# A change to a kernel

A Trainium2 kernel in raw Bass. Each change is traced through the code before it is run; then its result is given, and at the end why.

## The inputs

From the reference program:

~~~python
D_MODEL = 1024
BATCH = 1
SEQ = 1024
DEPTH = 2
DEC_BATCH = 8
DEC_SEQ = 8
PAST_LEN = 256
PAGE_SIZE = 128
N_A = DEPTH // 2
N_B = DEPTH - N_A
RET_HEADS = 8
RET_DK = D_MODEL // RET_HEADS
RET_DV = 2 * RET_DK
RET_QK_W = RET_HEADS * RET_DK
RET_V_W = RET_HEADS * RET_DV
RET_IN_W = 2 * RET_QK_W + 2 * RET_V_W
RET_CHUNK = 128
ROPE_BASE = 10000.0
SB_HEADS = 16
SB_DH = D_MODEL // SB_HEADS
SB_W = SB_HEADS * SB_DH
SB_IN_W = 2 * SB_W
SB_QBLOCK = 128
SB_BIAS_INIT = -6.0
EPS = 1e-6
kernel_name = "yoco_retention_stickbreaking_step"
F32 = jnp.float32
_drawn_inputs = setup_inputs
def setup_inputs(seed: int = 0) -> dict:
    key = jax.random.key(seed)
    ks = jax.random.split(key, 24)
    n_pages = PAST_LEN // PAGE_SIZE
    n_used = DEC_BATCH * n_pages
    n_pool = n_used + max(n_used // 4, 1)
    nrm = jax.random.normal
    page_table = jax.random.permutation(ks[0], n_pool)[:n_used].reshape(DEC_BATCH, n_pages).astype(jnp.int32)
    return {
        "x_prompt": nrm(ks[1], (BATCH, SEQ, D_MODEL), F32),
        "x_sample": nrm(ks[2], (DEC_BATCH, DEC_SEQ, D_MODEL), F32),
        "state_ret": 0.1 * nrm(ks[3], (N_A, DEC_BATCH, RET_HEADS, RET_DK, RET_DV), F32),
        "cache_k": nrm(ks[4], (n_pool, PAGE_SIZE, SB_HEADS, SB_DH), F32),
        "cache_v": nrm(ks[5], (n_pool, PAGE_SIZE, SB_HEADS, SB_DH), F32),
        "page_table": page_table,
        "c_prompt": nrm(ks[6], (BATCH, D_MODEL), F32),
        "c_sample": nrm(ks[7], (DEC_BATCH, D_MODEL), F32),
        "ada_w": nrm(ks[8], (DEPTH, D_MODEL, 3 * D_MODEL), F32) * D_MODEL ** -0.5,
        "ada_b": 0.01 * nrm(ks[9], (DEPTH, 3 * D_MODEL), F32),
        "norm_g": 1.0 + 0.05 * nrm(ks[10], (DEPTH, D_MODEL), F32),
        "ret_w_in": nrm(ks[11], (N_A, D_MODEL, RET_IN_W), F32) * D_MODEL ** -0.5,
        "ret_norm_g": 1.0 + 0.05 * nrm(ks[12], (N_A, RET_V_W), F32),
        "ret_w_out": nrm(ks[13], (N_A, RET_V_W, D_MODEL), F32) * RET_V_W ** -0.5,
        "kv_norm_g": 1.0 + 0.05 * nrm(ks[14], (D_MODEL,), F32),
        "w_kv": nrm(ks[15], (D_MODEL, 2 * SB_W), F32) * D_MODEL ** -0.5,
        "sb_q_g": 1.0 + 0.05 * nrm(ks[16], (N_B, SB_DH), F32),
        "sb_k_g": 1.0 + 0.05 * nrm(ks[17], (SB_DH,), F32),
        "sb_w_in": nrm(ks[18], (N_B, D_MODEL, SB_IN_W), F32) * D_MODEL ** -0.5,
        "sb_w_out": nrm(ks[19], (N_B, SB_W, D_MODEL), F32) * SB_W ** -0.5,
        "sb_bias": SB_BIAS_INIT + 0.5 * nrm(ks[20], (N_B, SB_HEADS), F32),
    }
def setup_inputs(seed=0):
    import zlib
    import numpy as np
    out = dict(_drawn_inputs(seed))
    spreads = {}
    factors = {'ret_norm_g': 2.675, 'sb_q_g': 42.999, 'sb_bias': 5.026}
    for name, (base, spread) in spreads.items():
        noise = np.random.default_rng([zlib.crc32(name.encode()), seed]).standard_normal(out[name].shape)
        drawn = base * np.exp(spread * noise) if base else spread * noise
        out[name] = __import__('jax').numpy.asarray(drawn.astype(out[name].dtype))
    for name, factor in factors.items():
        out[name] = (out[name] * factor).astype(out[name].dtype)
    return out
~~~

## The kernel

This version passes the check below. Parts that the changes do not touch are left out, as marked.

~~~python
import math
from contextlib import ExitStack
import concourse.bass as bass
from concourse import mybir
from concourse.alu_op_type import AluOpType as ALU
ACT = mybir.ActivationFunctionType
AX = mybir.AxisListType
F32 = mybir.dt.float32
F32R = mybir.dt.float32r
I32 = mybir.dt.int32
P = 128
D = 1024
KD = D // P
SEQ = 1024
NPT = SEQ // P
NT = NPT + 1
DB, DS = 8, 8
NS = DB * DS
# ... lines 19 to 22 left out
H = 8
DK, DV = 128, 256
AH = 16
# ... lines 26 to 31 left out
        def sem(name):
            made.append(nc.alloc_semaphore(f"{prefix}_{name}"))
            return made[-1]
# ... lines 35 to 62 left out
        at = nc.sbuf_base
# ... lines 64 to 84 left out
        first = FirstWeights(nc, "ao", t_in["sb_w_out"][0], KD)
# ... lines 86 to 91 left out
        def sb(name, shape, dt=F32):
            return ctx.enter_context(nc.sbuf_tensor(name, shape, dt))
# ... lines 94 to 96 left out
        gate_at = nc.sbuf_base
        self.gate = sb("gate", [NC, 2, D])
        self.parts = nc.alloc_sbuf_tensor_at("kq_parts", [P, 2, NB // P, P], F32R, offset=gate_at)
        self.take = nc.alloc_sbuf_tensor_at("pa_take", [P, 4, NB], F32, offset=gate_at)
# ... lines 101 to 117 left out
        at = -(-nc.sbuf_base // 32) * 32
# ... lines 119 to 124 left out
    QKV = 2 * DK + DV
    def __init__(self, nc, loaded):
        QKV = self.QKV
        self.loaded = loaded
        self.at = at = at_top(nc, 2 * KD * (QKV + DV) * 4)
# ... lines 130 to 141 left out
def opening(nc, t_in, ps, h, head):
    ctx = ExitStack()
    with ctx:
        def sb(name, shape, dt=F32):
            return ctx.enter_context(nc.sbuf_tensor(f"op_{name}", shape, dt))
        sem = semaphores(nc, ctx, "op")
# ... lines 148 to 156 left out
        bias = sb("bias", [P, NB])
# ... lines 158 to 165 left out
        def bank(name, n=1):
            return ctx.enter_context(nc.psum_tensor(f"op_{name}", [P, n, NB], F32))
# ... lines 168 to 173 left out
        squared, rooted, inverted, scaled, turned, taken = (sem("squared"), sem("rooted"), sem("inverted"), sem("scaled"),
# ... lines 175 to 260 left out
        def _(dve):
# ... lines 262 to 277 left out
            def take(t):
                r = rows(t)
                dve.wait_ge(turned, t + 1)
                for n in range(2):
                    src = tr[:, 2 * (t % 2) + n, :].rearrange("p (k c) -> p k c", c=P)[:, :, 0:r]
                    dst = h.raw[:, 4 * n:4 * n + 4, t * P:t * P + r] if t < NPT else h.raw_s[:, 4 * n:4 * n + 4, :]
                    nc.vector.tensor_copy(dst, src).then_inc(taken, 1)
# ... lines 285 to 310 left out
def tile_preparation(nc, ps, sem, sets, x, xn, full, squares, small, tr, proj, xn_free, h_free):
# ... lines 312 to 321 left out
    def act_slot(act, n, s):
# ... lines 323 to 331 left out
        if n == 0 and s in unrated:
# ... lines 333 to 337 left out
            nc.scalar.activation(root[0:r, s:s + 1], ss[0:r, s:s + 1], ACT.Sqrt, scale=1.0 / D,
                                 bias=ps.eps[0:r]).then_inc(rooted, 1)
# ... lines 340 to 386 left out
def product(nc, dst, h_hi, h_lo, w_hi, w_lo, t, before=None):
# ... lines 388 to 423 left out
def retention_heads(nc, t_in, t_out, ps, h_in, w_of, first, ahead, block, sem):
    ctx = ExitStack()
    with ctx:
        def sb(name, shape, dt=F32):
            return ctx.enter_context(nc.sbuf_tensor(f"rt_{name}", shape, dt))
        h_hi, h_lo, h_raw, h_raw_s = h_in.hi, h_in.lo, h_in.raw, h_in.raw_s
        R = 2
        CR = 10
        QKV = 2 * DK + DV
# ... lines 433 to 436 left out
        state = sb("state", [P, DV])
# ... lines 438 to 450 left out
        rot = sb("rot", [P, R, 2, DK])
        k_hi = sb("k_hi", [P, R, DK], F32R)
        k_lo = sb("k_lo", [P, R, DK], F32R)
# ... lines 454 to 456 left out
        v_hi = sb("v_hi", [P, R, DV], F32R)
        v_lo, v = overlaid(nc, ctx, "rt_v_lo", "rt_v", [P, R, DV])
        q_hi = sb("q_hi", [P, R, P], F32R)
        q_lo = sb("q_lo", [P, R, P], F32R)
        qk_t = sb("qk_t", [P, R, 2, P])
        q_diag = sb("q_diag", [P, DB, NS])
        assert nc.sbuf_base >= ahead.gates_at, (nc.sbuf_base, ahead.gates_at)
        probs_hi = sb("probs_hi", [P, P], F32R)
        probs_lo, probs = overlaid(nc, ctx, "rt_probs_lo", "rt_probs", [P, P])
        state_hi = sb("state_hi", [P, DV], F32R)
        state_lo = sb("state_lo", [P, DV], F32R)
# ... lines 468 to 478 left out
        def bank(name, n=1):
            return ctx.enter_context(nc.psum_tensor(f"rt_{name}", [P, n, NB], F32))
        acc, acc_g = ahead.acc, bank("acc_g", 2)
        tr, sc, out, st = bank("tr"), bank("sc"), bank("out"), bank("st")
        consts = sem("consts")
# ... lines 484 to 486 left out
        taken, taken_g, rotated, turned = sem("taken"), sem("taken_g"), sem("rotated"), sem("turned")
        turned_out, scored, masked, attended = sem("turned_out"), sem("scored"), sem("masked"), sem("attended")
# ... lines 489 to 496 stand in the diff
        first_made, first_hi, first_lo = sem("first_made"), sem("first_hi"), sem("first_lo")
# ... lines 498 to 505 left out
        PARTS = NPT // 2
# ... lines 507 to 512 stand in the diff
        TURN_ORDER = [0, 1, NPT // 2, 2, 3]
# ... lines 514 to 582 left out
        def _(pool):
# ... lines 584 to 613 stand in the diff
        def _(pe):
            pe.sem_inc(projected, CR)
            pe.sem_inc(projected_g, 1)
            pe.sem_inc(attended, CR)
            pe.sem_inc(gate_made, 1)
            def turn(h, t):
                pe.wait_ge(rotated, after(h, t))
# ... lines 621 to 626 left out
            def score(h, t):
                r = rows(t)
                pe.wait_ge(turned_out, after(h, t))
                pe.wait_ge(masked, freed(h, t, 1))
                if t == 0:
# ... lines 632 to 642 stand in the diff
                        for c in range(4):
                            b, tokens = 4 * (c % 2) + 2 * (c // 2) + i, slice(32 * (c % 2), 32 * (c % 2) + 32)
# ... lines 645 to 669 stand in the diff
                        for g in range(4):
                            dst = (acc[:, 0], st[:, 0], acc[:, 1], tr[:, 0])[g]
                            part = slice(32 * g, 32 * (g + 1))
                            last = nc.tensor.matmul(dst[:, i * DV:(i + 1) * DV], k_own[part, i, :], v[part, t % R, :],
                                                    start=i == 0, stop=True, skip_group_check=True, tile_position=(32 * g, 0))
                last.then_inc(attended, 1)
# ... lines 676 to 697 left out
            def gate_part(h):
                pe.wait_ge(ada_loaded, (h + 1) * 16)
                pe.wait_ge(cond_s, h + 1)
                pe.wait_ge(masked, after(h, NPT))
                for c in range(4):
# ... lines 703 to 711 stand in the diff
                m = TURN_ORDER[n]
                if n == 0:
                    pe.wait_ge(new_ready, h + (CR + 1))
                else:
                    pe.wait_ge(o_out, h * TURNS + (n + 1))
                for t in range(2 * m, min(2 * m + 2, NT)):
                    pe.wait_ge(rated, after(h, t))
# ... lines 719 to 721 left out
                last.then_inc(o_turned, 1)
# ... lines 723 to 729 stand in the diff
                    def before(k, t=t):
# ... lines 731 to 738 left out
                    else:
                        product(nc, acc[:, t % 2, 0:QKV], h_hi, h_lo, w_hi, w_lo, t, before).then_inc(projected, 1)
                    if t:
                        turn(h, t - 1)
                    elif not first:
# ... lines 744 to 750 stand in the diff
                    else:
# ... lines 752 to 769 left out
            for k in range(first.KT):
                if k == 3:
                    turn_o(H - 1, TURNS - 1)
                a = ahead.a_raw[:, 0, k, :] if k < ahead.own else o_t[:, k - ahead.own, 0:P]
                nc.tensor.matmul(acc[:, 0, :], a, first.raw[:, k, :], start=k == 0, stop=k == first.KT - 1).then_inc(first_made, 1)
        @block.scalar
        def _(act):
            act.sem_inc(taken, CR)
            act.sem_inc(raw_taken, CR)
# ... lines 779 to 785 stand in the diff
                    src = acc[:, t % 2, :]
                else:
                    act.wait_ge(merged, h + 1)
                    src = qkv_s
                act.wait_ge(rotated, freed(h, t, R))
                act.wait_ge(attended, freed(h, t, R))
                nc.scalar.copy(v[0:r, t % R, :], src[0:r, 2 * DK:QKV])
# ... lines 793 to 805 stand in the diff
                if t == NPT:
# ... lines 807 to 813 stand in the diff
                r, src = rows(t), out[0:rows(t), 0, 0:DV]
                if t < NPT:
                    act.wait_ge(attended, after(h, t))
# ... lines 817 to 827 left out
            def split_g(h, q):
                act.wait_ge(g_loaded, (h + 1) * 16)
                nc.scalar.copy(g_hi[:, 4 * q:4 * q + 4, :], g_raw[:, 4 * q:4 * q + 4, :]).then_inc(g_hi_s, 1)
            def head(h, last, opens=False):
                for t in range(NT):
                    if t >= 3:
                        take_o(h, t - 3)
# ... lines 835 to 842 stand in the diff
                        split_samples()
                for t in range(NT):
                    if t < 3:
                        take_o(h, NT + t - 3)
                    if t == 3:
                        act.wait_ge(inverted, h + 1)
                        act.wait_ge(o_taken, after(h, NPT))
                        nc.scalar.activation(root[:], ss[:], ACT.Sqrt, scale=1.0 / DV, bias=ps.eps[:]).then_inc(rooted, 1)
# ... lines 851 to 857 stand in the diff
# ... lines 858 to 876 left out
            def fill_x(part, k):
                cols = slice(part * 2 * P, (part + 1) * 2 * P)
                nc.scalar.activation(h_raw[:, k, cols], h_raw[:, k, cols], ACT.Identity, scale=ps.gain[:, 0, k, 0:1],
                                     bias=ps.shift[:, 0, k, 0:1]).then_inc(h_full, 1)
# ... lines 881 to 900 left out
        def _(dve):
# ... lines 902 to 930 left out
            dve.sem_inc(own, own_n.up())
# ... lines 932 to 934 left out
            def gate_part(h):
                dve.wait_ge(gate_made, h + 2)
                for c in range(4):
# ... lines 938 to 944 stand in the diff
                dve.wait_ge(rotated, freed(h, t, 1))
                dve.wait_ge(own, own_n.now())
                halves = raw[0:r, t % R].rearrange("p n (a c) -> p n a c", a=2)
                table = sin[0:r, t].rearrange("p (a c) -> p a c", a=2)
                nc.vector.tensor_tensor(by_cos[0:r], raw[0:r, t % R], cos[0:r, t].unsqueeze(1).to_broadcast([r, 2, DK]), ALU.mult)
                for a in range(2):
                    last = nc.vector.tensor_tensor(by_sin[0:r, :, a * 64:(a + 1) * 64], halves[:, :, 1 - a, :],
                                                   table[:, a, :].unsqueeze(1).to_broadcast([r, 2, 64]), ALU.mult)
# ... lines 953 to 968 stand in the diff
                dve.wait_ge(rotated, after(h, NPT))
                for g in range(4):
                    part, b = slice(32 * (g % 2), 32 * (g % 2) + 32), 4 * (g % 2) + 2 * (g // 2)
                    last = nc.vector.tensor_tensor(k_own[32 * g:32 * (g + 1)], rot[part, NPT % R, 1, :].unsqueeze(1).to_broadcast([32, 2, DK]),
                                                   own_rows[part, b:b + 2].unsqueeze(2).to_broadcast([32, 2, DK]), ALU.mult)
                last.then_inc(k_own_s, 1)
            def join(h):
                dve.wait_ge(attended, after(h, NPT))
# ... lines 977 to 979 left out
            def update(h, t, opens):
                decay = tables[:, 0 if t < NPT else 1, 2, bass.ds(h, 1)]
                dve.wait_ge(attended, after(h, t))
# ... lines 983 to 995 stand in the diff
                    join(h)
                    for n, src in enumerate((acc[:, 0], acc[:, 1], st[:, 0], tr[:, 0])):
# ... lines 998 to 1002 left out
                    nc.vector.tensor_scalar(old[:], old[:], decay, None, ALU.mult).then_inc(new_ready, 1)
                    dve.sem_inc(state_ready, 1)
            def steps(h, s, opens):
# ... lines 1006 to 1012 stand in the diff
                nc.vector.tensor_tensor(w_lo[:, part, :], w_raw[:, part, :], w_hi[:, part, :].bitcast(F32),
                                        ALU.subtract).then_inc(w_lo_s, 1)
            def split_g(h, q):
                dve.wait_ge(g_hi_s, h * 2 + (q + 1))
                part = slice(4 * q, 4 * q + 4)
                nc.vector.tensor_tensor(g_lo[:, part, :], g_raw[:, part, :], g_hi[:, part, :].bitcast(F32),
                                        ALU.subtract).then_inc(g_lo_s, 1)
# ... lines 1020 to 1053 left out
            def head(h, last, opens=False):
                for t in range(NT):
# ... lines 1056 to 1058 left out
                    if t == NPT:
                        dve.wait_ge(projected, after(h, t))
                        dve.wait_ge(taken, h * NT + CR)
                        nc.vector.tensor_copy(qkv_s[:], acc[0:NS, t % 2, :]).then_inc(own, own_n.up())
                        dve.wait_ge(own, own_n.now())
                        nc.vector.tensor_tensor(qkv_s[:], qkv_s[:], acc[NS:P, t % 2, :], ALU.add).then_inc(merged, 1)
# ... lines 1065 to 1071 stand in the diff
                        split_samples()
                for t in range(NT):
                    if t:
                        steps(h, NT + t, opens)
# ... lines 1076 to 1119 left out
    def __init__(self, u, heads, c0, n, first, last, b=None):
        self.u, self.heads, self.c0, self.n, self.first, self.last, self.b = u, heads, c0, n, first, last, b
        self.scans = max(1, len(heads))
        self.wide = n * self.scans
        self.closes = heads[-1:] != (0,)
# ... lines 1125 to 1132 left out
        def sb(name, shape, dt=F32):
            nonlocal at
            made = nc.alloc_sbuf_tensor_at(f"sa_{name}", shape, dt, offset=at)
            at += -(-4 * math.prod(shape[1:]) // 32) * 32
            return made
# ... lines 1138 to 1144 left out
        self.bias = sb("bias", [P, 2])
# ... lines 1146 to 1161 left out
class PairBuffers:
    def __init__(self, nc):
        self.at = at = -(-nc.sbuf_base // 32) * 32
        def sb(name, shape, dt=F32):
            nonlocal at
            made = nc.alloc_sbuf_tensor_at(f"pa_{name}", shape, dt, offset=at)
            at += -(-4 * math.prod(shape[1:]) // 32) * 32
            return made
        self.parts = nc.alloc_sbuf_tensor_at("kq_parts_q", [P, 2, 2, NB // P, P], F32R, offset=at)
        self.k_t = sb("k_t0", [P, 2, SEQ], F32R)
        self.q_hi = sb("q_hi0", [P, 2, SEQ], F32R)
# ... lines 1173 to 1179 stand in the diff
        self.g_out = sb("g_out", [P, 2, NB])
        self.end = at
HEAD_LOADS = 12
def load_heads(sp, ps, pair, k_t, q_hi, q_lo, signal):
# ... lines 1184 to 1197 left out
        self.at = pairs.at
# ... lines 1199 to 1204 left out
        at = pairs.gates_at + SEQ * 4
# ... lines 1206 to 1208 left out
        at = pairs.queries_at + KD * SEQ * 4
# ... lines 1210 to 1216 left out
def attention(nc, t_in, t_out, ps, proj, first, sa, held, pairs, kq_stored, ctx, sem):
    with ctx:
        def sb(name, shape, dt=F32):
            return ctx.enter_context(nc.sbuf_tensor(f"pa_{name}", shape, dt))
        PAIRS = AH // 2
        UNITS = PAIRS * NPT
# ... lines 1223 to 1225 left out
        pieces = []
# ... lines 1227 to 1232 left out
        HALF = len(pieces) // 2
        at = HALF + 13 - 9
# ... lines 1235 to 1239 left out
        NPC = len(pieces)
# ... lines 1241 to 1243 left out
        ends = [max(p for p in range(NPC) if pieces[p].u == u) for u in range(UNITS)]
        def sums_done(p):
            return len([n for n in range(p + 1) if pieces[n].closes])
# ... lines 1247 to 1258 left out
        def keys_written(p):
            return [(in_small(p), hh, key_column(p), key_column(p) + pieces[p].n) for hh in pieces[p].heads]
        def last_reader(p):
            if pieces[p].b is not None:
# ... lines 1263 to 1269 stand in the diff
        head_rows, bias = pairs.head_rows, pairs.bias
        w_t = sb("w_t", [P, WR, NB])
        v2 = sb("v2", [P, 2, NPT, 2 * DH])
        k_t = [pairs.k_t, sb("k_t1", [P, 2, SEQ], F32R)]
        q_hi = [pairs.q_hi, sb("q_hi1", [P, 2, SEQ], F32R)]
        q_lo = [pairs.q_lo, sb("q_lo1", [P, 2, SEQ], F32R)]
        take_after = sb("take", [P, TR - 4, NB])
# ... lines 1277 to 1280 left out
        def after(p):
            return after_small if in_small(p) else after_key
        def take(p):
            return ps.take[:, p % TR] if p % TR < 4 else take_after[:, p % TR - 4]
        def bank(name, n=1):
            return ctx.enter_context(nc.psum_tensor(f"pa_{name}", [P, n, NB], F32))
# ... lines 1287 to 1361 left out
        def wait_taken(engine, p):
            if on_vector(p):
# ... lines 1364 to 1369 stand in the diff
            for n, count in enumerate(KQ_STORES):
# ... lines 1371 to 1373 left out
        def _(sp):
# ... lines 1375 to 1408 left out
            def load_values(b):
                if b >= RING:
                    sp.wait_ge(attended, sums_done(sample_at[b - RING]))
# ... lines 1412 to 1415 left out
            load_g(0)
# ... lines 1417 to 1423 stand in the diff
                at = pieces[p]
# ... lines 1425 to 1497 left out
        def _(pe):
# ... lines 1499 to 1543 left out
            def turn_w(p):
                n = pieces[p].wide
                pe.wait_ge(weighed, p + 1)
                wait_turning(pe, "weights", p)
                dst = turning("weights", p)
                for b in range(n // P):
                    last = nc.tensor.transpose(dst[:, b * P:(b + 1) * P], take(p)[:, b * P:(b + 1) * P], ps.ident[:])
                if pieces[p].b is not None:
                    last = nc.tensor.transpose(dst[0:NS, NPG * P:(NPG + 1) * P], take(p)[:, PAST:NK], ps.ident[:])
                last.then_inc(w_turned, 1)
            def attend(p):
                at = pieces[p]
                wait_taken(pe, p)
# ... lines 1557 to 1564 stand in the diff
                if at.first and at.u % 4 == 0 and at.u >= NPT:
                    pe.wait_ge(out_taken, at.u // 4 - 1)
                if at.u % NPT == 0 and at.first:
                    pe.wait_ge(loaded["v"][pair % 2], 16 * (pair // 2 + 1))
                blocks = at.n // P
                for b in range(blocks):
                    for hh in range(2):
                        values = v2[:, pair % 2, at.c0 // P + b, hh * DH:(hh + 1) * DH]
                        if len(at.heads) == 2:
                            weights = w_t[:, p % WR, (hh * blocks + b) * P:(hh * blocks + b + 1) * P]
                        else:
                            weights = w_t[:, (p - 1 + hh) % WR, b * P:(b + 1) * P]
                        last = nc.tensor.matmul(out[hh * DH:(hh + 1) * DH, at.u // 4 % 2, t % 4 * P:(t % 4 + 1) * P], values,
                                                weights, start=at.first and b == 0, stop=at.last and b == blocks - 1,
                                                tile_position=(0, hh * DH))
                last.then_inc(attended, 1)
# ... lines 1581 to 1623 left out
            for p in range(NPC):
# ... lines 1625 to 1629 left out
                    turn_pages(*page_slots[p])
# ... lines 1631 to 1647 stand in the diff
            pe.wait_ge(sticks, NPC)
# ... lines 1649 to 1748 left out
        def _(dve):
# ... lines 1750 to 1819 left out
            def gate(u):
                pair, t = where(u)
                dve.wait_ge(attended, sums_done(ends[u]))
                if u % NPT < 4:
                    dve.wait_ge(loaded["g"][pair % 2], 16 * (pair // 2 + 1))
                own = g_t[:, pair % 2, t // 4 * NB:(t // 4 + 1) * NB]
                dst = held.own_raw[:, t // 4 * NB:(t // 4 + 1) * NB] if pair == PAIRS - 1 else own
                nc.vector.tensor_tensor(dst, out[:, u // 4 % 2, :], own, ALU.mult).then_inc(out_taken, 1)
# ... lines 1828 to 1836 stand in the diff
                    dve.wait_ge(g_stored[0], 16 * (NPT // 2))
# ... lines 1838 to 1841 left out
                    nc.vector.tensor_tensor(y, y, opened_s, ALU.mult).then_inc(s_opened, 1)
# ... lines 1843 to 1851 left out
            for p in range(NPC):
                if p:
# ... lines 1854 to 1861 stand in the diff
                    take_gates()
                if p - 1 in new_slots and new_slots[p - 1] == 2:
                    ready_samples()
                if sample_before(p, LAG + 2) is not None:
                    own_heads(sample_before(p, LAG + 2))
                if sample_before(p, LAG + 4) is not None:
                    gate_sample(sample_before(p, LAG + 4))
# ... lines 1869 to 1875 stand in the diff
                cols, hi = slice(t * P, (t + 1) * P), held.hi(t)
                nc.vector.tensor_tensor(held.lo[:, t - held.FIRST], held.raw[:, t - held.FIRST],
                                        hi[:, 0:held.LOADED].bitcast(F32), ALU.subtract)
                nc.vector.tensor_tensor(held.own_lo[:, cols], held.own_raw[:, cols],
                                        hi[:, held.LOADED].bitcast(F32), ALU.subtract).then_inc(a_lo_s, 1)
# ... lines 1881 to 1891 left out
def retained_out(nc, t_in, ps, first, x, rated, proj, ahead, kept, block, sem):
    ctx = ExitStack()
    with ctx:
        def sb(name, shape, dt=F32):
            return ctx.enter_context(nc.sbuf_tensor(f"ro_{name}", shape, dt))
# ... lines 1897 to 1932 left out
        def slot(n, k):
# ... lines 1934 to 2143 left out
def shared_kv_and_queries(nc, t_in, t_out, ps, x, rated, proj, pairs, kq_stored, handed, block, sem):
    ctx = ExitStack()
    with ctx:
        def sb(name, shape, dt=F32):
            return ctx.enter_context(nc.sbuf_tensor(f"kq_{name}", shape, dt))
# ... lines 2149 to 2166 left out
        tr = ctx.enter_context(nc.psum_tensor("kq_tr", [P, 4, NB], F32))
# ... lines 2168 to 2171 left out
        taken, squared, summed, rooted, normed, ready = (sem("taken"), sem("squared"), sem("summed"), sem("rooted"),
# ... lines 2173 to 2239 left out
        x_stored, gates_stored, consts = sem("x_stored"), sem("gates_stored"), sem("consts")
# ... lines 2241 to 2245 left out
        def _(sp):
# ... lines 2247 to 2252 left out
            for c, (w, n, _, _, _) in enumerate(chunks):
# ... lines 2254 to 2269 left out
                elif c == 3:
# ... lines 2271 to 2273 left out
                    sp.dma_start(full_flat[0:NC, 0:2 * D], t_in["ada_b"][1:2, 0:2 * D].to_broadcast([NC, 2 * D])).then_inc(bias_loaded, 16)
            sp.wait_ge(x_stored, 32)
            sp.wait_ge(gates_stored, 16)
# ... lines 2277 to 2283 stand in the diff
            sp.wait_ge(heads_loaded, 16 * HEAD_LOADS)
            sp.wait_ge(taken, len(steps))
# ... lines 2286 to 2349 left out
        def _(act):
# ... lines 2351 to 2356 left out
            for s, (c, t) in enumerate(steps):
# ... lines 2358 to 2363 left out
                if chunks[c][2] is not None:
# ... lines 2365 to 2376 left out
                    nc.scalar.activation(root[0:r, m % 2, :], ss[0:r, m % 2, :], ACT.Sqrt, scale=1.0 / DH,
                                         bias=ps.eps[0:r]).then_inc(rooted, 1)
# ... lines 2379 to 2395 left out
        def _(dve):
# ... lines 2397 to 2402 left out
            for s, (c, t) in enumerate(steps):
# ... lines 2404 to 2442 left out
                if s == ADA_ADD:
                    dve.wait_ge(ada_used, ADA_STEPS)
                    dve.wait_ge(bias_loaded, 16)
                    for n in range(2 * CG):
# ... lines 2447 to 2450 left out
                        if mid < c1:
                            gate = ps.gate[:, 1, mid - 2 * D:c1 - 2 * D]
                            last = nc.vector.tensor_tensor(gate, src[:, mid - c0:CW], gate, ALU.add)
                    last.then_inc(mod_added, 1)
                if s == ADA_ADD + 2:
# ... lines 2456 to 2458 left out
                    nc.vector.scalar_tensor_tensor(ps.gain[:, 2, :, :], m[:, 1], 1.0, ps.norm_g[:].unsqueeze(2).to_broadcast([P, KD, NC]),
                                                   ALU.add, ALU.mult).then_inc(mod_ready, 1)
                    dve.wait_ge(mod_ready, 1)
                if 3 <= t < 3 + SPLITS and c + 1 < len(chunks):
# ... lines 2463 to 2470 stand in the diff
                pool.wait_ge(parts_lo, m + 1)
# ... lines 2472 to 2513 left out
        at = at_top(nc, KT * NB * 4)
# ... lines 2515 to 2520 left out
    at = nc.sbuf_base
# ... lines 2522 to 2529 left out
        at = at_top(nc, 2 * NS * KD * 4 + 2 * SEQ * KD * 4 + 4 * KD * NB * 4)
        self.at = at
# ... lines 2532 to 2574 left out
        last = nc.tensor.matmul(dst, hi, w_lo, start=False, stop=t == NPT and k == KD - 1)
# ... lines 2576 to 2581 left out
def output(nc, t_in, t_out, ps, first, sa, held):
    ctx = ExitStack()
    with ctx:
        def sb(name, shape, dt=F32):
            return ctx.enter_context(nc.sbuf_tensor(f"ao_{name}", shape, dt))
        sem = semaphores(nc, ctx, "ao")
# ... lines 2588 to 2797 left out
    t_in = {name: nc.dram_tensor("in_" + name, a.shape, mybir.dt.from_np(a.dtype), kind="ExternalInput").ap()
            for name, a in arrays.items()}
# ... lines 2800 to 2803 left out
~~~

## The check

Each version is built for the chip and then run in the instruction-level simulator with its race detector on. The run must end, and the outputs must be finite and agree with the reference within bounds. A version can fail by a data race, a semaphore race, a deadlock, NaN or inf, wrong values, a read of memory that it has not written, or a refusal by the build. The simulator fills memory that was never written with NaN and refuses most reads of bytes that still belong to an earlier tile.

## Change 1, to the kernel above

~~~diff
--- before.py
+++ after.py
@@ -489,8 +489,7 @@
         o_taken, state_ready, new_ready = sem("o_taken"), sem("state_ready"), sem("new_ready")
         rooted, inverted, rated, cleared = sem("rooted"), sem("inverted"), sem("rated"), sem("cleared")
         state_stored, old_stored, o_stored = sem("state_stored"), sem("old_stored"), sem("o_stored")
-        raw_taken, v_lo_s, k_lo_s = sem("raw_taken"), sem("v_lo"), sem("k_lo")
-        q_lo_s, probs_lo_s, state_lo_s = sem("q_lo"), sem("probs_lo"), sem("state_lo")
+        raw_taken, rests = sem("raw_taken"), sem("rests")
         o_turned, o_out, last_stored = sem("o_turned"), sem("o_out"), sem("last_stored")
         own = sem("own")
         ahead_loaded, ahead_hi = sem("ahead_loaded"), sem("ahead_hi")
@@ -507,6 +506,12 @@
         H_READY = PARTS * KD + 1
         def after(h, t):
             return h * NT + (CR + t + 1)
+        PARTED = NPT - 1
+        def parted(opens, t):
+            return not opens and t < PARTED
+        PER_HEAD = 5 * PARTED - 2
+        def rests_by(h, t):
+            return (h - 1) * PER_HEAD + (5 * t + 3 if t else 3)
         GATES = 5
         G_PARTS = [(0, 0), (0, 1), (1, 0), None, (1, 1), (2, 0), (2, 1), (3, 0), (3, 1)]
         G_ENDS = {1: 0, 4: 1, 6: 2, 8: 3}
@@ -584,30 +589,30 @@
             nc.gpsimd.memset(q_diag[:], 0.0).then_inc(cleared, 1)
             def rest_of_state(h, t):
                 pool.wait_ge(state_ready, after(h, t))
-                nc.gpsimd.tensor_tensor(state_lo[:], state[:], state_hi[:].bitcast(F32), ALU.subtract).then_inc(state_lo_s, 1)
+                nc.gpsimd.tensor_tensor(state_lo[:], state[:], state_hi[:].bitcast(F32), ALU.subtract).then_inc(rests, 1)
             def rest_of_probs(h, t):
                 pool.wait_ge(masked, after(h, t))
-                nc.gpsimd.tensor_tensor(probs_lo[:], probs[:], probs_hi[:].bitcast(F32), ALU.subtract).then_inc(probs_lo_s, 1)
+                nc.gpsimd.tensor_tensor(probs_lo[:], probs[:], probs_hi[:].bitcast(F32), ALU.subtract).then_inc(rests, 1)
             def rest_of_q(h, t):
                 pool.wait_ge(turned_out, after(h, t))
                 nc.gpsimd.tensor_tensor(q_lo[:, t % R, :], qk_t[:, t % R, 0, :], q_hi[:, t % R, :].bitcast(F32),
-                                        ALU.subtract).then_inc(q_lo_s, 1)
+                                        ALU.subtract).then_inc(rests, 1)
             def rest_of_v(h, t):
                 pool.wait_ge(taken, after(h, t))
-                nc.gpsimd.tensor_tensor(v_lo[:, t % R, :], v[:, t % R, :], v_hi[:, t % R, :].bitcast(F32), ALU.subtract).then_inc(v_lo_s, 1)
+                nc.gpsimd.tensor_tensor(v_lo[:, t % R, :], v[:, t % R, :], v_hi[:, t % R, :].bitcast(F32), ALU.subtract).then_inc(rests, 1)
             def rest_of_k(h, t):
                 pool.wait_ge(rotated, after(h, t))
                 nc.gpsimd.tensor_tensor(k_lo[:, t % R, :], rot[:, t % R, 1, :], k_hi[:, t % R, :].bitcast(F32),
-                                        ALU.subtract).then_inc(k_lo_s, 1)
-            with pool.Fori(0, H) as h:
-                for t in range(NPT + 3):
-                    if 0 <= t - 3 < NPT - 1:
+                                        ALU.subtract).then_inc(rests, 1)
+            with pool.Fori(1, H) as h:
+                for t in range(PARTED + 2):
+                    if 0 < t - 1 < PARTED:
+                        rest_of_q(h, t - 1)
+                    if 0 <= t - 3 < PARTED - 1:
                         rest_of_state(h, t - 3)
-                    if 0 <= t - 2 < NPT:
+                    if 0 <= t - 2 < PARTED:
                         rest_of_probs(h, t - 2)
-                    if 0 < t - 1 < NPT:
-                        rest_of_q(h, t - 1)
-                    if t < NPT:
+                    if t < PARTED:
                         rest_of_v(h, t)
                         rest_of_k(h, t)
         @block.tensor
@@ -632,11 +637,11 @@
                     pe.wait_ge(gate_added, h + 1)
                 nc.tensor.matmul(sc[0:r, 0, 0:r], qk_t[:, t % R, 1, 0:r], qk_t[:, t % R, 0, 0:r],
                                  start=True, stop=True).then_inc(scored, 1)
-            def attend(h, t):
+            def attend(h, t, opens):
                 r, slot, into = rows(t), t % R, out[0:rows(t), 0, 0:DV]
-                pe.wait_ge(masked, after(h, t))
                 pe.wait_ge(o_taken, freed(h, t, 1))
                 if t == NPT:
+                    pe.wait_ge(masked, after(h, t))
                     pe.wait_ge(old_loaded, (h + 1) * 16)
                     pe.wait_ge(k_own_s, h + 1)
                     for i in range(2):
@@ -645,25 +650,27 @@
                             nc.tensor.matmul(out[32 * c:32 * (c + 1), 0, 0:DV], q_diag[:, b, tokens], old[:, b, :], start=i == 0,
                                              stop=i == 1 and c >= 2, tile_position=(0, 32 * c))
                     nc.tensor.matmul(into, probs[0:r, 0:r], v[0:r, slot, :], start=False, stop=True)
-                else:
-                    pe.wait_ge(v_lo_s, h * NPT + (t + 1))
-                    pe.wait_ge(probs_lo_s, h * NPT + (t + 1))
+                elif parted(opens, t):
+                    pe.wait_ge(rests, rests_by(h, t))
                     nc.tensor.matmul(into, probs_hi[:], v_hi[:, slot, :], start=True, stop=False)
                     nc.tensor.matmul(into, probs_hi[:], v_lo[:, slot, :], start=False, stop=False)
                     nc.tensor.matmul(into, probs_lo[:], v_hi[:, slot, :], start=False, stop=t == 0)
                     if t:
-                        pe.wait_ge(q_lo_s, h * (NPT - 1) + t)
-                        pe.wait_ge(state_lo_s, h * (NPT - 1) + t)
                         nc.tensor.matmul(into, q_hi[:, slot, :], state_hi[:], start=False, stop=False)
                         nc.tensor.matmul(into, q_hi[:, slot, :], state_lo[:], start=False, stop=False)
                         nc.tensor.matmul(into, q_lo[:, slot, :], state_hi[:], start=False, stop=True)
-                if t < NPT:
-                    pe.wait_ge(k_lo_s, h * NPT + (t + 1))
                     pe.wait_ge(state_ready, freed(h, t, 1) if t else h * NT + CR)
                     nc.tensor.matmul(st[:, 0, 0:DV], k_hi[:, slot, :], v_hi[:, slot, :], start=True, stop=False)
                     nc.tensor.matmul(st[:, 0, 0:DV], k_hi[:, slot, :], v_lo[:, slot, :], start=False, stop=False)
                     last = nc.tensor.matmul(st[:, 0, 0:DV], k_lo[:, slot, :], v_hi[:, slot, :], start=False, stop=True)
                 else:
+                    pe.wait_ge(masked, after(h, t))
+                    pe.wait_ge(state_ready, after(h, t - 1) if t else h * NT + CR)
+                    if t:
+                        nc.tensor.matmul(into, qk_t[:, slot, 0, :], state[:], start=True, stop=False)
+                    nc.tensor.matmul(into, probs[:], v[:, slot, :], start=t == 0, stop=True)
+                    last = nc.tensor.matmul(st[:, 0, 0:DV], rot[:, slot, 1, :], v[:, slot, :], start=True, stop=True)
+                if t == NPT:
                     pe.wait_ge(state_ready, after(h, NPT - 1))
                     pe.wait_ge(taken, after(h, NPT))
                     for i in range(2):
@@ -703,9 +710,9 @@
                     last = nc.tensor.matmul(sc[32 * c:32 * c + NC, 0, 0:DV], cond_now[:], ada_g[:, c * DV:(c + 1) * DV],
                                             start=True, stop=True, tile_position=(0, 32 * c))
                 last.then_inc(gate_made, 1)
-            def later_steps(h, s):
+            def later_steps(h, s, opens):
                 if 0 <= s - 3 < NT:
-                    attend(h, s - 3)
+                    attend(h, s - 3, opens)
                 if 0 < s - 2 < NT:
                     score(h, s - 2)
             def turn_o(h, n):
@@ -723,7 +730,7 @@
             def head(h, first=False):
                 pe.wait_ge(new_ready, h + CR)
                 for t in range(NT):
-                    later_steps(h, t)
+                    later_steps(h, t, first)
                     pe.wait_ge(taken, freed(h, t, 2))
                     if t == NPT:
                         pe.wait_ge(h_lo_s, H_READY)
@@ -744,7 +751,7 @@
                         turn_o(h - 1, TURNS - 1)
                 pe.wait_ge(g_lo_s, (h + 1) * 2)
                 for t in range(NT):
-                    later_steps(h, NT + t)
+                    later_steps(h, NT + t, first)
                     if G_PARTS[t] is None:
                         pe.wait_ge(taken_g, h * GATES + 2)
                         sample_gates().then_inc(projected_g, 1)
@@ -779,7 +786,7 @@
             act.sem_inc(taken_g, 1)
             act.sem_inc(turned_out, CR)
             act.sem_inc(o_taken, CR)
-            def take(h, t):
+            def take(h, t, opens):
                 r, kind = rows(t), 0 if t < NPT else 1
                 if t < NPT:
                     act.wait_ge(projected, after(h, t))
@@ -793,13 +800,16 @@
                 for n in range(2):
                     last = nc.scalar.activation(raw[0:r, t % R, n, :], src[0:r, n * DK:(n + 1) * DK], ACT.Copy,
                                                 scale=tables[0:r, kind, n, bass.ds(h, 1)])
-                last.then_inc(raw_taken, 1)
+                if t == NPT or parted(opens, t):
+                    last.then_inc(raw_taken, 1)
+                else:
+                    act.sem_inc(raw_taken, 1)
                 if t == NPT:
                     last = nc.scalar.copy(v[NS:P, t % R, :], src[0:r, 2 * DK:QKV])
-                else:
+                elif parted(opens, t):
                     last = nc.scalar.copy(v_hi[:, t % R, :], src[:, 2 * DK:QKV])
                 last.then_inc(taken, 1)
-            def turn_out(h, t):
+            def turn_out(h, t, opens):
                 r = rows(t)
                 act.wait_ge(turned, h * NT + (t + 1))
                 act.wait_ge(attended, freed(h, t, R))
@@ -807,7 +817,7 @@
                     nc.scalar.copy(diagonal(q_diag, DB, NS, DS), tr[:, 0, 0:NS].rearrange("p (b i) -> p b i", i=DS))
                 src = tr[:, 0, 0:2 * P].rearrange("p (n c) -> p n c", n=2)[:, :, 0:r]
                 last = nc.scalar.copy(qk_t[:, t % R, :, 0:r], src)
-                if 0 < t < NPT:
+                if t and parted(opens, t):
                     last = nc.scalar.copy(q_hi[:, t % R, :], tr[:, 0, 0:P])
                 last.then_inc(turned_out, 1)
             def take_o(h, t):
@@ -835,8 +845,8 @@
                     if t in (2, 3):
                         split_g(h, t - 2)
                     if t:
-                        turn_out(h, t - 1)
-                    take(h, t)
+                        turn_out(h, t - 1, opens)
+                    take(h, t, opens)
                     if opens and t < 2 * (PARTS - 1):
                         split_x(t // 2 + 1, (t % 2) * 4, (t % 2) * 4 + 4)
                     elif opens and t == 2 * (PARTS - 1):
@@ -851,7 +861,7 @@
                     if not last and 4 <= t < 8:
                         split_w(h + 1, t - 4)
                     if t == 0:
-                        turn_out(h, NT - 1)
+                        turn_out(h, NT - 1, opens)
                     if t == 4:
                         act.wait_ge(merged_g, h + 1)
                         nc.scalar.activation(g_s, g_s, ACT.Silu).then_inc(taken_g, 1)
@@ -938,7 +948,7 @@
                     gate = ps.gate[:, 0, c * DV:(c + 1) * DV]
                     last = nc.vector.tensor_tensor(gate, sc[32 * c:32 * c + NC, 0, 0:DV], gate, ALU.add)
                 last.then_inc(gate_added, 1)
-            def rotate(h, t):
+            def rotate(h, t, opens):
                 r = rows(t)
                 dve.wait_ge(raw_taken, after(h, t))
                 dve.wait_ge(attended, freed(h, t, R))
@@ -953,16 +963,16 @@
                 last.then_inc(own, own_n.up())
                 dve.wait_ge(own, own_n.now())
                 last = nc.vector.tensor_tensor(rot[0:r, t % R], by_cos[0:r], by_sin[0:r], ALU.add)
-                if t < NPT:
+                if parted(opens, t):
                     last = nc.vector.tensor_tensor(k_hi[:, t % R, :], by_cos[:, 1], by_sin[:, 1], ALU.add)
                 last.then_inc(rotated, 1)
-            def mask(h, t):
+            def mask(h, t, opens):
                 r = rows(t)
                 dve.wait_ge(scored, h * NT + (t + 1))
                 table = causal[:, 0:P] if t < NPT else causal[0:NS, P:P + NS]
                 dve.wait_ge(attended, freed(h, t, 1))
                 last = nc.vector.tensor_tensor(probs[0:r, 0:r], sc[0:r, 0, 0:r], table, ALU.mult)
-                if t < NPT:
+                if parted(opens, t):
                     last = nc.vector.tensor_tensor(probs_hi[:], sc[:, 0, 0:P], table, ALU.mult)
                 last.then_inc(masked, 1)
             def spread_k(h):
@@ -983,13 +993,14 @@
                 if t == 0:
                     if not opens:
                         dve.wait_ge(state_stored, h * 16)
-                    nc.vector.tensor_scalar(state_hi[:], st[:, 0, 0:DV], decay, None, ALU.mult)
+                    if parted(opens, t + 1):
+                        nc.vector.tensor_scalar(state_hi[:], st[:, 0, 0:DV], decay, None, ALU.mult)
                     nc.vector.tensor_scalar(state[:], st[:, 0, 0:DV], decay, None, ALU.mult).then_inc(state_ready, 1)
                 elif t < NPT:
                     dve.wait_ge(state_ready, after(h, t - 1))
                     nc.vector.tensor_tensor(state_sum[:], st[:, 0, 0:DV], state[:], ALU.add).then_inc(own, own_n.up())
                     dve.wait_ge(own, own_n.now())
-                    if t < NPT - 1:
+                    if parted(opens, t + 1):
                         nc.vector.tensor_scalar(state_hi[:], state_sum[:], decay, None, ALU.mult)
                     nc.vector.tensor_scalar(state[:], state_sum[:], decay, None, ALU.mult).then_inc(state_ready, 1)
                 else:
@@ -1006,7 +1017,7 @@
                 if 0 <= s - 3 < NT:
                     update(h, s - 3, opens)
                 if 0 <= s - 2 < NT:
-                    mask(h, s - 2)
+                    mask(h, s - 2, opens)
             def split_w(h, q):
                 dve.wait_ge(w_hi_s, h * 4 + (q + 1))
                 part = slice(2 * q, 2 * q + 2)
@@ -1065,7 +1076,7 @@
                         steps(h, NT, opens)
                     if t == 0 and not opens:
                         take_turned(h - 1, TURNS - 1)
-                    rotate(h, t)
+                    rotate(h, t, opens)
                     if opens and t < 2 * (PARTS - 1):
                         split_x(t // 2 + 1, (t % 2) * 4, (t % 2) * 4 + 4)
                     elif opens and t == 2 * (PARTS - 1):
@@ -1173,7 +1184,6 @@
         self.gates_at = at
         self.g_t = sb("g_t", [P, 2, SEQ])
         self.head_rows = sb("head_rows", [AH, P])
-        self.bias_row = sb("bias_row", [P, AH])
         self.bias = sb("bias", [P, 2, AH])
         self.queries_at = at
         self.q_lo = sb("q_lo0", [P, 2, SEQ], F32R)
@@ -1263,7 +1273,7 @@
                 return max([q for q in range(p) if pieces[q].b is not None], default=None)
             return max([q for q in range(p) if pieces[q].b is None for (*h, a, b) in keys_read(q)
                         for (*g, c, d) in keys_written(p) if h == g and a < d and c < b], default=None)
-        LAG, TR, WR, KR = 3, 5, 4, 3
+        LAG, TR, WR, KR = 3, 5, 5, 3
         sb("pairs", [P, (pairs.end - pairs.at) // 4])
         assert nc.sbuf_base == pairs.end
         g_out, g_t = pairs.g_out, pairs.g_t
@@ -1364,6 +1374,19 @@
                 engine.wait_ge(w_taken_v, len([n for n in range(p + 1) if on_vector(n)]))
             else:
                 engine.wait_ge(w_taken_a, len([n for n in range(p + 1) if not on_vector(n)]))
+        batches, held_back = {}, []
+        for p, at in enumerate(pieces):
+            if at.b is not None and held_back:
+                batches[held_back[-1] + LAG + 1] = held_back
+                held_back = []
+            if at.closes:
+                held_back = held_back + [p]
+            if at.b is not None or len(held_back) == (2 if p < HALF else 1) or at.closes and at.last and at.u % 4 == 3:
+                batches[p + LAG + 1] = held_back
+                held_back = []
+        attend_step = {p: step for step, batch in batches.items() for p in batch}
+        gate_step = {attend_step[ends[u]] + 1: u for u in range(3, UNITS, 4)}
+        assert len(attend_step) == sums_done(NPC - 1) and len(gate_step) == UNITS // 4
         def sample_before(p, lag):
             return pieces[p - lag].b if p >= lag else None
         def kq_landed(engine):
@@ -1417,7 +1440,7 @@
             load_pair(1)
             load_v(1)
             load_g(1)
-            v_slots = {ends[NPT * pair - 1] + 4: pair + 1 for pair in range(1, PAIRS - 1)}
+            v_slots = {ends[NPT * pair - 1] + 5: pair + 1 for pair in range(1, PAIRS - 1)}
             g_slots = {ends[NPT * pair - 1] + 8: pair + 1 for pair in range(1, PAIRS - 1)}
             turned_at = {max(p for p in page_slots if page_slots[p][0] == b) + 1: b for b in range(DB)}
             for p in range(NPC):
@@ -1557,8 +1580,6 @@
                 if at.b is not None:
                     attend_sample(p, at.b)
                     return
-                if not at.closes:
-                    return
                 if len(at.heads) == 1:
                     wait_taken(pe, p - 1)
                 pair, t = where(at.u)
@@ -1631,17 +1652,18 @@
                 project(slices_before(p, 0), slices_before(p, 1))
                 if p >= LAG:
                     turn_w(p - LAG)
-                if p >= LAG + 1:
-                    attend(p - LAG - 1)
+                for q in batches.get(p, ()):
+                    attend(q)
                 project(slices_before(p, 1), slices_before(p + 1, 0))
                 if p == G_END + 2:
                     turn_gates()
                 if sample_before(p, LAG + 3) is not None:
                     fold(sample_before(p, LAG + 3))
-            for p in range(NPC, NPC + LAG):
-                turn_w(p - LAG)
-                attend(p - LAG - 1)
-            attend(NPC - 1)
+            for p in range(NPC, NPC + LAG + 1):
+                if p < NPC + LAG:
+                    turn_w(p - LAG)
+                for q in batches.get(p, ()):
+                    attend(q)
             pe.wait_ge(next_loaded, 16)
             pe.wait_ge(ahead_loaded, 16 * (NPT - held.FIRST))
             pe.wait_ge(out_taken, 2 * PAIRS - 1)
@@ -1828,9 +1850,9 @@
                 if u % NPT == NPT - 1:
                     dve.wait_ge(out_taken, u // 4 + 1)
                     dve.sem_inc(gated, 1)
-            def gate_at(p):
-                if pieces[p].u is not None and p == ends[pieces[p].u] and pieces[p].u % 4 == 3:
-                    gate(pieces[p].u)
+            def gate_at(step):
+                if step in gate_step:
+                    gate(gate_step[step])
             def finish_gates(t):
                 if t == NPT:
                     dve.wait_ge(made, NT)
@@ -1854,8 +1876,7 @@
                     scan(p - 1)
                 if p >= LAG:
                     take_w(p - LAG)
-                if p >= LAG + 2:
-                    gate_at(p - LAG - 2)
+                gate_at(p)
                 for t in steps_done_at(p):
                     finish_gates(t)
                 if p == G_END + 3:
@@ -1869,7 +1890,7 @@
             scan(NPC - 1)
             for p in range(NPC - LAG, NPC):
                 take_w(p)
-            for p in range(NPC - LAG - 2, NPC):
+            for p in range(NPC, NPC + LAG + 3):
                 gate_at(p)
             def rest_a(t):
                 dve.wait_ge(a_hi_s, t - held.FIRST)
@@ -2277,7 +2298,7 @@
             sp.wait_ge(parts_stored[2], 16 * K_TURNS)
             for n in range(2):
                 sp.wait_ge(parts_stored[n], 16 * NPT // 2)
-            sp.dma_start(pairs.bias_row[:], t_in["sb_bias"].to_broadcast([P, AH])).then_inc(consts, 16)
+            sp.dma_start(pairs.bias[:, 0], t_in["sb_bias"].to_broadcast([P, AH])).then_inc(consts, 16)
             for n in range(2):
                 sp.wait_ge(parts_stored[n], 16 * len(Q_CHUNKS) * NPT // 2)
             load_heads(sp, ps, 0, pairs.k_t, pairs.q_hi, pairs.q_lo, heads_loaded)
@@ -2463,8 +2484,7 @@
                     split(c + 1, t - 3)
                 if c == GATES and t == AHEAD_AT:
                     dve.wait_ge(consts, 16)
-                    nc.vector.tensor_copy(pairs.bias[:, 0], pairs.bias_row[:])
-                    nc.vector.tensor_scalar(pairs.bias[:, 1], pairs.bias_row[:], -1.0, None, ALU.mult)
+                    nc.vector.tensor_scalar(pairs.bias[:, 1], pairs.bias[:, 0], -1.0, None, ALU.mult)
         @block.gpsimd
         def _(pool):
             def store_parts(s, m):
~~~

### Trace

1. The diff, hunk by hunk.
- Six `*_lo_s` and `v_lo_s` semaphores become one, `rests`. New names: `PARTED` = 7, `parted`, `PER_HEAD` = 33, `rests_by`.
- The Pool loop runs heads 1..7, with 9 steps, in the order q, state, probs, v, k, all incrementing `rests`.
- `attend` takes `opens`: a parted branch with one wait on `rests`, and an unparted branch with whole fp32 operands `probs`, `v`, `state`, `rot`, `qk_t`. `later_steps` and `head` pass the flag on.
- `take`: `raw_taken` comes from an activation if `t == NPT or parted(opens, t)`, else from `act.sem_inc`. `v_hi` and `q_hi` are written only when parted, through `turn_out`.
- `rotate`, `mask` and `update` write `k_hi`, `probs_hi` and `state_hi` only when parted.
- `bias_row` is removed; the DMA writes `bias[:, 0]` directly.
- `WR` goes from 4 to 5; `batches`, `attend_step` and `gate_step` are added, `attend` runs by batch and `gate_at` by step; `v_slots` goes from +4 to +5.

2. Count of `rests` per head. The Pool issues 7 v, 7 k, 7 probs, 6 q (1..6) and 6 state (0..5): 33 in all. `PER_HEAD = 5 * PARTED - 2` gives 33. The per-head base `(h - 1) * PER_HEAD` is right for `pool.Fori(1, H)`; head 0 is never parted, so nothing waits there.

3. Order within a head, by hand.
- Step 0: v0 (1), k0 (2).
- Step 1: v1 (3), k1 (4).
- Step 2: q1 (5), probs0 (6), v2 (7), k2 (8).
- Step 3: q2 (9), state0 (10), probs1 (11), v3 (12), k3 (13).
- Step 8: state5 (32), probs6 (33).
So `attend(h, t)` needs 5t + 6 for t up to 5 and 33 for t = 6.

4. Does `rests_by` give those counts? `(h - 1) * PER_HEAD + (5 * t + 3 if t else 3)` gives 3 at t = 0, 8 at t = 1, 33 at t = 6. Only t = 6 agrees. At head 1, t = 0, the wait of 3 is met once v1 is done, with probs0 still three instructions later. At t = 1 the wait of 8 is met by k2, while state0 is 10 and probs1 is 11.

5. Does some other PE wait cover `probs_hi` and `probs_lo` for `attend(h, 0)`? The old `pe.wait_ge(masked, after(h, t))` now stands only under `t == NPT` and in the unparted branch. What remains ahead of the reads is `o_taken` and `rests`; `state_ready` comes after them.

In `later_steps(h, 3)`, `attend(h, 0)` is issued before `score(h, 1)`, the score whose wait on `masked` would cover `mask(h, 0)`. The latest printed `turn` before it is `turn(h, 1)` at t = 2, which waits on `rotated` for t = 1. On the Vector engine `mask(h, 0)` belongs to `steps(h, 2)`, after `rotate(h, 1)`. Thus nothing printed orders the DVE's write of `probs_hi` or the Pool's write of `probs_lo` before `nc.tensor.matmul(into, probs_hi[:], v_hi...)`. That is an unordered write and read of SBUF.

6. Is `state_hi` at t = 1 covered elsewhere? `pe.wait_ge(state_ready, freed(h, t, 1) ...)` stands after the `state_hi` and `state_lo` matmuls. `rests` at 8 does not include state0. The same gap.

7. Now `take` in head 0, where `parted` is always false. For t = 0 the two `nc.scalar.activation(raw[0:r, t % R, n, :], ...)` are issued, then `act.sem_inc(raw_taken, 1)`. Only `last.then_inc(taken, 1)` is attached to the second activation. The question is whether a bare `sem_inc` waits for the activation. The Trainium skill's PSUM page says an increment done by a sequencer-only instruction can fire once earlier instructions are dispatched, before they complete. The kernel has the contrast in `dve.wait_ge(out_taken, u // 4 + 1)` placed before `dve.sem_inc(gated, 1)`.

8. Who reads `raw` next? `rotate(0, 0)` waits on `raw_taken` with `after(0, 0)` = CR + 1 = 11, which that increment meets on top of the initial `act.sem_inc(raw_taken, CR)`. Its other waits are `attended`, `rotated` and `own`, none of which follows the activation at t = 0. Then `nc.vector.tensor_tensor(by_cos[0:r], raw[0:r, t % R], ...)` reads both slices of `raw`. `taken` is waited on by the DVE only at `t == NPT` in the printed lines; lines 1056 to 1058 are left out. On the printed lines the read is unordered with the ACT writes, in the very first head, and again at t = 7 of every later head.

9. The mixed increments of `raw_taken`: at t = 6 of a later head an activation carries it, at t = 7 the sequencer does. The latter could overtake the former, so a wait might be met by another increment. That is a semaphore race in principle, but it needs head 1, after the place in step 8.

10. The unparted `attend`. `qk_t` is ordered by the wait on `turned_out` in `score(h, t)`; `rot` by `turn(h, t)`, which waits on `rotated`; `v` because `turn_out(h, t)` is issued on ACT after `take(h, t)` and ACT is FIFO. `state[:]` is covered by `pe.wait_ge(state_ready, after(h, t - 1) ...)`, here placed before the read. All operands are fp32, and `st` is written by one matmul with `start=True`. This branch closes.

11. Skipped writes. `state_hi` is written under `parted(opens, t + 1)`, so t = 0..5, and read at t = 1..6. `q_hi` is written for t = 1..6. Every parted read has a writer of that name.

12. The bias. `bias[:, 0]` is `[P, AH]`, the same shape as the DMA source, and the DVE waits `consts` 16 before reading it for `bias[:, 1]`. Later readers are in lines left out.

13. Attention batches. A batch is attended at its last piece + 4, while its weights are turned at piece + 3; `attend` still waits `wait_taken`. `gate_step` comes one step after, and the tail `range(NPC, NPC + LAG + 3)` reaches the last attend at NPC + 3 plus one. `WR` = 5 adds 2 KiB per partition; the total cannot be formed from the printed lines. The reuse wait for `w_t` is left out.

14. Weighing. Both findings are missing orders between engines on SBUF bytes. The earliest is `raw` in head 0: a sequencer increment stands in for completion. The second is certain by count: `rests_by` is 3 short for t = 0..5, with the `masked` wait gone. Neither makes anything wait too long, so a deadlock is not expected, and the race detector should report unordered accesses before values are compared. The forecast is a data race.

Verdict before the run: it fails with a data race (chance of passing: 4 in 100).

### Result

The version failed with a data race.

~~~text
RaceCondition: Single-core race (core 0)
READ(rt_raw) without proper synchronization with prior op WRITE(rt_raw) which is Activation instruction #41, but this READ is only synchronized with Activation instructions through #39.
Prior Instruction I-1949 : ACT Activation out=[dt.float32@rt_raw_set:[[512, 128], [1, 128]]] in=[dt.float32@rt_acc_set:[[1024, 128], [1, 128]], 0, dt.float32@rt_tables_set:[[48, 128], [1, 1]], 0] func=ActivationFunctionType.Copy 
Current Instruction I-2660 : DVE TensorTensor wait:S[rt_own]>=1 out=[dt.float32@rt_by_cos_set:[[256, 128], [1, 256]]] in=[dt.float32@rt_raw_set:[[512, 128], [1, 256]], dt.float32@rt_cos_set:[[1152, 128], [0, 2], [1, 128]]] op=AluOpType.mult 
~~~

## Trying a fix

Steps 7 and 8 found it: ACT #41 is the second `raw` write at head 0, t = 0; the DVE `by_cos` read is ordered only through #39. ACT must wait on `taken` before `sem_inc(raw_taken, 1)`. Steps 4 to 6's short `rests_by` is mended too.

~~~diff
--- before.py
+++ after.py
@@ -512,5 +512,5 @@
         PER_HEAD = 5 * PARTED - 2
         def rests_by(h, t):
-            return (h - 1) * PER_HEAD + (5 * t + 3 if t else 3)
+            return (h - 1) * PER_HEAD + min(5 * t + 6, PER_HEAD)
         GATES = 5
         G_PARTS = [(0, 0), (0, 1), (1, 0), None, (1, 1), (2, 0), (2, 1), (3, 0), (3, 1)]
@@ -803,6 +803,4 @@
                 if t == NPT or parted(opens, t):
                     last.then_inc(raw_taken, 1)
-                else:
-                    act.sem_inc(raw_taken, 1)
                 if t == NPT:
                     last = nc.scalar.copy(v[NS:P, t % R, :], src[0:r, 2 * DK:QKV])
@@ -810,4 +808,7 @@
                     last = nc.scalar.copy(v_hi[:, t % R, :], src[:, 2 * DK:QKV])
                 last.then_inc(taken, 1)
+                if t < NPT and not parted(opens, t):
+                    act.wait_ge(taken, after(h, t))
+                    act.sem_inc(raw_taken, 1)
             def turn_out(h, t, opens):
                 r = rows(t)
~~~

The increment of `raw_taken` now follows completion of both activations, and its count is unchanged. The wait on `rests` now reaches `probs_lo` at 5t + 6, capped at 33, and through the Pool's own waits covers `probs_hi` and `state_hi`. The Pool work before that count needs only `attended` through t - 1, so no cycle is expected. The risk left is the batched attention, whose wait for reuse of `w_t` is left out. Chance of passing: 80 in 100.

The patched version passed the check.

The pass confirms that ACT's wait on `taken` cures the `raw` race; the patched version was not run on a chip. ACT gives up dispatching past that wait. "ACT must wait on `taken`" is too strong: `rotate` could wait on `taken` instead, since the second activation carries it when unparted. That head 0 runs unparted rests on left-out lines. The message does not show which of the two writes of `raw` ACT #41 is, so calling it the second is unsupported; the increment followed the completion of neither. No run tested the `rests_by` hunk alone.

## Why change 1 failed

The rule comes from the Trainium skill's PSUM page: semaphore ops run on the sequencer, which waits for earlier instructions to be dispatched, not to complete. Before the change, `last.then_inc(raw_taken, 1)` sat on the second activation for every t. A chip could therefore read stale `raw` too; not run.

For `rests`, a wait on a shared counter has to reach the position of the latest increment needed.

The trace in hindsight. Steps 7 and 8 decided it: the bare increment, and 10 + 1 = 11 meeting the wait. Step 1 is false in "Six `*_lo_s` and `v_lo_s` semaphores": five are removed. Its "through `turn_out`" is wrong for `v_hi`, which `take` writes; only `q_hi` is written in `turn_out`.

The second fault, steps 3 to 6, recounts correctly: the needs are 6, 11, 16, 21, 26, 31, 33 against 3, 8, 13, 18, 23, 28, 33. No run showed it; the patched version has the needed counts.

Step 9's overtaking does not follow: before `take(h, 7)`, `turn_out(h, 6)` waits `turned`, and `turn(h, 6)` waits a `rotated` that DVE gives only after the wait on `raw_taken` for t = 6 is met (the increment of `turned` is in left-out lines).

Head 0 being unparted (steps 2, 7) and the place of `steps(h, 2)` on DVE (step 5) rest on left-out lines. Step 13's reuse of `w_t` also rests on left-out lines; the patched version passed with it untouched.

To carry over. When a change replaces an increment attached to a producing instruction by a bare `sem_inc` on the same engine, find each consumer's wait and check that another completion-attached increment covers the access, either through the consumer's own waits or through a wait that the engine makes before the `sem_inc`, or that an explicit drain of the engine stands between the producing instruction and the `sem_inc`.
